# A change to a kernel

A Trainium2 kernel in Tile. Each change is traced through the code before it is run; then its result is given, and at the end why.

## The inputs

From the reference program:

~~~python
D_MODEL = 1024
BATCH = 1
SEQ = 512
DEPTH = 1
GRID_W = 64
CTX_LEN = 256
N_MOD = 6
EPS = 1e-6
RW_HEAD_DIM = 64
RW_HEADS = (D_MODEL // 2) // RW_HEAD_DIM
RW_WIDTH = RW_HEADS * RW_HEAD_DIM
RW_DECAY_LORA = 64
RW_AAA_LORA = 64
RW_GATE_LORA = 128
RW_GN_EPS = 1e-5 * RW_HEAD_DIM
CONV_K = 3
HG_KEY_DIM = 64
HG_VAL_DIM = 64
HG_HEADS = (D_MODEL // 2) // HG_VAL_DIM
HG_KWIDTH = HG_HEADS * HG_KEY_DIM
HG_VWIDTH = HG_HEADS * HG_VAL_DIM
HG_CHUNK = 32
D_MIX = RW_WIDTH + HG_VWIDTH
IN_SPLITS = (RW_WIDTH, RW_WIDTH, RW_WIDTH, 2 * RW_DECAY_LORA, 2 * RW_AAA_LORA, RW_GATE_LORA,
             HG_KWIDTH, HG_KWIDTH, HG_KWIDTH, HG_VWIDTH, HG_VWIDTH)
P_IN = sum(IN_SPLITS)
N_EXPERTS = 64
N_GROUPS = 8
TOPK_GROUPS = 4
TOP_K = 8
D_EXPERT = D_MODEL // 4
D_SHARED = D_MODEL // 4
ROUTE_SCALE = 2.5
MOE_BLOCK = 256
kernel_name = 'hybrid_rwkv7_hgrn2_moe_dit_layer'
~~~

The reference program's inputs, by name, type and shape:

~~~text
x: float32 [1, 512, 1024]
c: float32 [1, 1024]
ctx: float32 [1, 256, 1024]
c_ctx: float32 [1024]
w_mod: float32 [1, 1024, 6144]
b_mod: float32 [1, 6144]
norm1_g: float32 [1, 1024]
norm2_g: float32 [1, 1024]
w_in: float32 [1, 1024, 4480]
rw_conv: float32 [1, 3, 3, 1536]
rw_w0: float32 [1, 2, 512]
rw_w2: float32 [1, 2, 64, 512]
rw_a0: float32 [1, 2, 512]
rw_a2: float32 [1, 2, 64, 512]
rw_g2: float32 [1, 128, 512]
rw_k_k: float32 [1, 512]
rw_k_a: float32 [1, 512]
rw_r_k: float32 [1, 8, 64]
rw_lnx_g: float32 [1, 512]
rw_lnx_b: float32 [1, 512]
hg_lb_logits: float32 [2, 2, 512]
hg_norm_g: float32 [1, 64]
w_out: float32 [1, 1024, 1024]
router_w: float32 [1, 1024, 64]
router_b: float32 [1, 64]
exp_w_gate: float32 [1, 64, 1024, 256]
exp_w_up: float32 [1, 64, 1024, 256]
exp_w_down: float32 [1, 64, 256, 1024]
sh_w_gate: float32 [1, 1024, 256]
sh_w_up: float32 [1, 1024, 256]
sh_w_down: float32 [1, 256, 1024]
final_norm_g: float32 [1024]
~~~

## The kernel

This version passes the check below. Parts that the changes do not touch are left out, as marked.

~~~python
import math
from contextlib import ExitStack
import concourse.bass as bass
import concourse.tile as tile
from concourse import mybir
from concourse._compat import with_exitstack
F32 = mybir.dt.float32
FR = mybir.dt.float32r
BF = mybir.dt.bfloat16
I32 = mybir.dt.int32
U8 = mybir.dt.uint8
AF = mybir.ActivationFunctionType
OP = mybir.AluOpType
PSUM = bass.MemoryType.PSUM
D = 1024
SEQ = 512
CTX = 256
NT = SEQ + CTX
NCH = NT // 64
NCC = CTX // 64
NWL, NWR = 4, 1
LAG = 2
NADD = 6
NP = 4
NONE, NMIX = 18, 10
NTWO = 64 - NP - NONE - 2 * NMIX
OUT = [[('rw', 0), ('hg', 0)], [('rw', 1), ('rw', 2)], [('hg', 1), ('hg', 2)], [('hg', 3), ('rw', 3)]]
PLAN = {'W': (5, 195, 454, 106), 'P': (76, 299, 531, 185), 'E': (31, 271, 489, 172), 'O': (31, 126, 188, 169),
# ... lines 29 to 31 left out
NACC = SEQ + 128
KAPPA = math.exp(-0.5)
EPS = 1e-6
GN_EPS = 64e-5
@with_exitstack
def hybrid_layer(ctx, tc, x, c, xctx, c_ctx, w_mod, b_mod, norm1_g, norm2_g, w_in, rw_conv, rw_w0, rw_w2,
# ... lines 38 to 41 left out
    act, dve, pool, pe = nc.scalar, nc.vector, nc.gpsimd, nc.tensor
    def bc(ap, shape):
        return ap.to_broadcast(shape)
    def dram2(t, off, dims):
        return bass.AP(tensor=t.tensor, offset=t.offset + off, ap=[list(d) for d in dims])
    const = ctx.enter_context(tc.tile_pool(name="const", bufs=1))
    fa = ExitStack()
    psc = [fa.enter_context(tc.tile_pool(name="psA", bufs=1, space=PSUM))]
    def psb(tag, name):
        return psc[0].tile([128, 512], F32, name=name, tag="b" + tag)
    turn = [0]
    def pmm(name):
        turn[0] += 1
        return psb("01"[turn[0] % 2], name)
    def prw(name):
        turn[0] += 1
        return psb("45"[turn[0] % 2], name)
    jp = const.tile([128, 128], I32)
    pool.iota(jp, pattern=[[1, 128]], base=0, channel_multiplier=-1)
    ident = const.tile([128, 128], F32)
    dve.tensor_scalar(ident, jp, 0.0, None, op0=OP.is_equal)
    pidx_i = const.tile([128, 1], I32)
    pool.iota(pidx_i, pattern=[[1, 1]], base=0, channel_multiplier=1)
    pidx = const.tile([128, 1], F32)
    dve.tensor_copy(pidx, pidx_i)
    hm = const.tile([128, 2], F32)
    dve.tensor_scalar(hm[:, 0:1], pidx, 64.0, None, op0=OP.is_lt)
    dve.tensor_scalar(hm[:, 1:2], pidx, 64.0, None, op0=OP.is_ge)
    bones = const.tile([128, 2, 64], F32)
    dve.tensor_copy(bones, bc(hm[:, :, None], [128, 2, 64]))
    bonesf = bones.rearrange("p a b -> p (a b)")
    p64 = const.tile([128, 1], F32)
    dve.scalar_tensor_tensor(p64, hm[:, 1:2], -64.0, pidx, op0=OP.mult, op1=OP.add)
    col_i = const.tile([128, 64], I32)
    pool.iota(col_i, pattern=[[1, 64]], base=0, channel_multiplier=0)
    colf = const.tile([128, 64], F32)
    dve.tensor_copy(colf, col_i)
    rcolf = const.tile([128, 64], F32)
    dve.tensor_scalar(rcolf, colf, -1.0, 63.0, op0=OP.mult, op1=OP.add)
    rp64 = const.tile([128, 1], F32)
    dve.tensor_scalar(rp64, p64, -1.0, 63.0, op0=OP.mult, op1=OP.add)
    mks = const.tile([128, 2, 128], F32)
# ... lines 84 to 94 left out
    for n in (64, 32):
        t = const.tile([128, NT // n, n], BF, name=f"rs{n}")
# ... lines 97 to 100 left out
    for d in range(2):
        m = const.tile([128, 2, 128], U8, name=f"hgm{d}")
        mf = const.tile([128, 128], F32, name="hgmf")
# ... lines 104 to 112 left out
    hp = fh.enter_context(tc.tile_pool(name="hp", bufs=1))
    hTh = hp.tile([128, 8, NT], FR)
    hTl = hp.tile([128, 8, NT], FR)
    wp = fh.enter_context(tc.tile_pool(name="wp", bufs=2, reuse_waits="tile"))
    es = ExitStack()
    mp = es.enter_context(tc.tile_pool(name="mp", bufs=2))
    xp = es.enter_context(tc.tile_pool(name="xp", bufs=6))
    hT = mp.tile([128, 8, NT], F32, name="hT", bufs=1)
    xts = []
    for t in range(6):
        src = xctx if t < 2 else x
        r0 = t if t < 2 else t - 2
        xt = xp.tile([128, D], F32, name="xt")
        nc.sync.dma_start(xt, dram2(src, r0 * 128 * D, [[D, 128], [1, D]]))
        xts.append(xt)
    crow = mp.tile([16, 128], F32, bufs=1)
    for r, t in ((0, c), (8, c_ctx)):
        nc.sync.dma_start(crow[r:r + 8, :], dram2(t, 0, [[128, 8], [1, 128]]))
    ccol = mp.tile([128, 16], F32, bufs=1)
# ... lines 132 to 134 left out
    VR = dict(n1=16, w0=24, a0=32, kk=40, ka=44, rk=48, lg=52, lb=56, hlb=60, bm=76)
    vr, cvr = (mp.tile([128, 128], F32, name=n, bufs=1) for n in ("vr", "cvr"))
    pool.memset(vr, 0.0)
    pool.memset(cvr, 0.0)
    vc, cv = (const.tile([128, 128], F32, name=n) for n in ("vc", "cv"))
    lbt = const.tile([128, 8, 4], F32)
    lo = const.tile([128, 2, 8], F32)
    omka = const.tile([128, 4], F32)
    hgn = cv[:, 108:109]
    def V(name, i=0):
        return vc[:, VR[name] + i:VR[name] + i + 1]
    def vload(r, t, n, off=0):
        nc.gpsimd.dma_start(vr[r:r + n, :], dram2(t, off, [[128, n], [1, 128]]))
# ... lines 148 to 178 left out
    sg16 = const.tile([128, 16], F32)
    act.activation(sg16, ccol, AF.Sigmoid)
    sil = const.tile([128, 8, 32], F32)
# ... lines 182 to 184 left out
    sel = const.tile([128, 2], F32)
    m16 = const.tile([128, 1], F32)
    p32 = const.tile([128, 2], F32)
# ... lines 188 to 195 left out
    bones64 = const.tile([128, 128], F32)
    dve.tensor_scalar(bones64, bonesf, 1.0 / 64.0, None, op0=OP.mult)
    dram = ctx.enter_context(tc.tile_pool(name="dram", bufs=1, space=bass.MemoryType.DRAM))
    def dt(name, shape):
        return dram.tile(list(shape), F32, name=name)
    WCT = {False: 64, True: 128}
    PKW = {lat: 256 + 6 * w + 128 for lat, w in WCT.items()}
# ... lines 203 to 212 left out
    ACC = dt("acc", (NACC, D))
# ... lines 214 to 216 left out
    pers = fy.enter_context(tc.tile_pool(name="pers", bufs=1, side="right"))
    cv_a = pers.tile([128, 2048], F32, tag="y_rw")
    cv_b = pers.tile([128, 2048], F32, tag="y_hg")
    PC = const.tile([128, 4, 2, NCH], F32)
    marks, streams, WAIT = set(), {}, object()
    def need(*keys):
        while not marks.issuperset(keys):
            yield WAIT
    def banks(names):
        names = list(names)
        def get(name):
            names.append(names.pop(0))
            return psb(names[-1], name)
        return get
# ... lines 231 to 237 left out
    def s_weights():
        for i, (m, _) in enumerate(mseq):
            w = wp.tile([128, 8, 128], F32, name="w_raw", bufs=1)
# ... lines 241 to 244 left out
            wh = wp.tile([128, 8, 128], FR, name="w_hi")
            wl = wp.tile([128, 8, 128], FR, name="w_lo", bufs=2)
# ... lines 247 to 253 left out
    modc = const.tile([128, 16, 2], F32)
    with es:
        ssx = const.tile([128, 6, 2], F32)
        for t in range(6):
            sq = xp.tile([128, D], F32, name="sq", bufs=2)
# ... lines 259 to 271 left out
        for m in range(4):
# ... lines 273 to 275 left out
            for h in range(2):
                wm = mp.tile([128, 4, 512], F32, name="wm", bufs=4)
# ... lines 278 to 282 left out
            mr = mp.tile([128, 512], F32, name="mr")
# ... lines 284 to 287 left out
        for _ in range(6):
# ... lines 289 to 324 left out
    def rev(ap):
        return ap[:, ::-1]
    def step_chunk(n, d):
        if d == 0:
            return n
        return NCC - 1 - n if n < NCC else NCH - 1 - (n - NCC)
    def tok_major(src, dst, alloc):
        for g0, g1 in ((0, 4), (4, 6)):
            pt = alloc("p_tok")
            for g in range(g0, g1):
                pe.transpose(pt[:, (g - g0) * 128:(g - g0) * 128 + 128], src[:, g * 128:g * 128 + 128], ident)
            yield
            act.activation(dst[:, g0:g1].rearrange("p g v -> p (g v)"), pt[:, 0:(g1 - g0) * 128], AF.Copy)
            yield
    fq, fr, fv = ExitStack(), ExitStack(), ExitStack()
    fc0 = ExitStack()
    cpa = fc0.enter_context(tc.tile_pool(name="cpa", bufs=1, side="right", reuse_waits="tile"))
    y_0 = cpa.tile([128, SEQ], F32)
    xq = fq.enter_context(tc.tile_pool(name="xq", bufs=1, side="right", reuse_waits="tile"))
    rwc = fr.enter_context(tc.tile_pool(name="rwc", bufs=1, side="right"))
    pp = fr.enter_context(tc.tile_pool(name="pp", bufs=1, side="right", reuse_waits="tile"))
    xa = fr.enter_context(tc.tile_pool(name="xa", bufs=1, side="right", reuse_waits="tile"))
    cvp = fv.enter_context(tc.tile_pool(name="cvp", bufs=1, side="right", reuse_waits="tile"))
    w2p = rwc.tile([128, 512], F32)
    a2p = rwc.tile([128, 512], F32)
    for t, s in ((w2p, rw_w2), (a2p, rw_a2)):
        nc.sync.dma_start(t, dram2(s, 0, [[512, 128], [1, 512]]))
    twd = rwc.tile([128, NT], F32)
    adt = rwc.tile([128, NT], F32)
    spread = rwc.tile([12, 6, 128], F32)
    spi = cvp.tile([12, 6, 2, 64], I32, tag="vtk")
# ... lines 356 to 367 left out
        def v_(tap):
            dy, dx = divmod(tap, 3)
            return rw_[:, dy:dy + 8, dx:dx + 64]
# ... lines 371 to 400 left out
    def turned(src, dst):
        vtk = cvp.tile([128, NT // 128, 128], F32, name="vtk")
        yield from tok_major(src, vtk, pse)
        nc.sync.dma_start(dst, vtk)
        yield
    def s_evac():
        n = [0, 0]
        def out_(k):
            marks.update({('lc'[k], n[k]), ('out', sum(n))})
            n[k] += 1
        def evac(dst, pl, pcx, func=AF.Copy):
            act.activation(dst[:, CTX:], pl, func)
            out_(0)
            act.activation(dst[:, 0:CTX], pcx, func)
            out_(1)
# ... lines 416 to 422 left out
        sgd = cvp.tile([128, SEQ], F32, name="sgd", tag="vtk")
# ... lines 424 to 426 left out
        for j in range(4):
# ... lines 428 to 430 left out
            gt = cvp.tile([128, SEQ], F32, name="gt", tag="hgs", bufs=1)
# ... lines 432 to 435 left out
        for j, kind in porder:
            if kind == 'rw':
                if j >= 2:
                    yield from need(('bonus', j - 2))
                dst = [pp.tile([128, n_], F32, name=nm, bufs=2) for nm, n_ in (("kT", NT), ("rT", SEQ), ("vT", NT))]
# ... lines 441 to 448 left out
            for k, sc_ in ((0, 0.125), (1, 1.0)):
# ... lines 450 to 452 left out
                qg = cvp.tile([128, NT], F32, name="hgs", bufs=1)[:, 0:SEQ]
# ... lines 454 to 460 left out
            for k in range(3):
                i += 1
                yield from need(('proj', i))
                t = cvp.tile([128, NT], F32, name="hgs", bufs=1)
# ... lines 465 to 473 left out
    def rw_head(j):
        kT = st_[j]["kT"]
        sq = pp.tile([128, NT], F32, name="sqk", tag="b_")
# ... lines 477 to 482 left out
        rn = pp.tile([128, 12], F32, name="rn")
# ... lines 484 to 492 left out
        r12 = pp.tile([12, 128], F32, name="r12")
        dve.tensor_copy(r12, pn[0:12, 0:128])
        yield
        kk = pp.tile([128, NT], F32, name="kk")
# ... lines 497 to 506 left out
    def rw_gates(j, d):
# ... lines 508 to 510 left out
        sg = pp.tile([128, NT], F32, name="sg")
        a_ = pp.tile([128, NT], F32, name="asig")
# ... lines 513 to 525 left out
        b_ = pp.tile([128, NT], F32, name="b_")
# ... lines 527 to 529 left out
        px = pp.tile([128, NCH, 65], F32, name="pext")
# ... lines 531 to 538 left out
        if d == 0:
            if j:
                yield from need(('bonus', j - 1))
            st_[j]["msum"] = pp.tile([128, SEQ], F32, name="msum")
# ... lines 543 to 547 left out
    def rw_oper(j, d):
# ... lines 549 to 551 left out
        bk = xa.tile([128, NCH, 128], F32, name="BK")
        ar = xa.tile([128, NCH, 128], F32, name="AR")
        parts = ((0, NCH),) if d == 0 else ((0, NCC), (NCC, NCH))
        def st(t, q0, flip):
            v = t[:, c0:c1, q0:q0 + 64] if d == 0 else t[:, c0:c1, q0:q0 + 64][:, ::-1]
            return v[:, :, ::-1] if flip else v
# ... lines 558 to 571 left out
    def s_oper():
        for j in range(4):
            yield from need(('cols', j, 0))
            yield from rw_head(j)
            if j >= 2:
                yield from need(('bonus', j - 2))
            for d in range(2):
                yield from rw_gates(j, d)
                yield from need(('cols', j, 1), *([('scores', j - 1 + d, 1 - d)] if j or d else []))
                yield from rw_oper(j, d)
    def pk(j, lat, f0, f1, rows=slice(0, 128)):
        t = PK_d[j, lat]
        n = t.shape[0]
        W = PKW[lat]
        return bass.AP(tensor=t.tensor, offset=t.offset + rows.start * W + f0,
                       ap=[[W, rows.stop - rows.start], [128 * W, n], [1, f1 - f0]])
    def blk(t, d, q):
        return bass.AP(tensor=t.tensor, offset=t.offset + (d * 2 + q) * NCH * 2 * 1024,
                       ap=[[32, 32], [1024, 2 * NCH], [1, 32]])
    def rw_scores(j, d):
        bk, ar = st_[j]["ops"]
        SA = st_[j]["SA"]
        rd = slice(64 * d, 64 * d + 64)
        for n in range(0, NCH, 4):
# ... lines 596 to 599 left out
            st = xq.tile([128, 4, 2, 2, 64], F32, name="SC")
# ... lines 601 to 622 left out
        for n in range(0, NCH, 4):
# ... lines 624 to 629 left out
            kb = xq.tile([128, 4, 128], F32, name="KBs", bufs=2)
# ... lines 631 to 636 left out
    def rw_bonus(j):
        msum, rT, vT = (st_[j][n] for n in ("msum", "rT", "vT"))
        dve.scalar_tensor_tensor(msum, msum, V('rk', j), rT, op0=OP.mult, op1=OP.mult)
        yield
        pb = pss("p_bon")
        pe.matmul(pb, bonesf, msum, start=True, stop=True)
        yield
        dve.tensor_tensor(msum, pb, vT[:, CTX:], OP.mult)
        yield
        nc.sync.dma_start(BN_d[j], msum)
        marks.add(('bonus', j))
        yield
    def s_scores():
        for j in range(4):
            if j > 1:
                yield from need(('merged', j - 2))
            st_[j]["SA"] = xq.tile([128, NCH, 2, 64], F32, name="SA", bufs=2)
            for d in range(2):
                yield from need(('oper', j, d))
                yield from rw_scores(j, d)
            yield from need(('cols', j, 2))
            yield from rw_bonus(j)
    def rw_inverse(j):
        SA = st_[j]["SA"]
# ... lines 661 to 666 left out
        X = xq.tile([96, 32, 32], F32, name="X")
        nc.sync.dma_start(X.rearrange("p s t -> p (s t)"), lb_in)
        Y = xq.tile([96, 32, 32], F32, name="Y")
# ... lines 670 to 673 left out
        for t in range(31, 0, -1):
            tmp = xq.tile([96, 256], F32, name="tmpi")
# ... lines 676 to 689 left out
        NH = NCH // 2
        T1 = xq.tile([128, NCH, 2, 32], F32, name="T1", tag="Y")
# ... lines 692 to 695 left out
        W1 = xq.tile([128, NCH, 2, 32], F32, name="W1", tag="X")
# ... lines 697 to 722 left out
    def s_inverse():
        for j in range(4):
            yield from need(('scores', j, 1))
            yield from rw_inverse(j)
    def head_norm(sq, bank, eps):
        if 'sp8' not in nrm:
            yield from need(('scores', 3, 1))
            si = xq.tile([8, 4, 2, 64], I32, name="si", tag="KBs", bufs=2)
            pool.iota(si, pattern=[[2, 4], [1, 2], [0, 64]], base=0, channel_multiplier=-1)
            nrm['sp8'] = xq.tile([8, 4, 128], F32, name="sp8", tag="SC")
# ... lines 733 to 736 left out
        rr = xq.tile([128, 136], F32, name="rr", tag="KBs", bufs=2)
# ... lines 738 to 753 left out
    def rw_chain(j, bank, cp):
        S = None
# ... lines 756 to 759 left out
        def loads(n):
            if n >= NCH:
                return
            if n % 2 == 0:
                Wv = loaded['W', n // 2] = cp("Wv", [128, 2, 2, 128], n // 2)
                for d in range(2):
                    ap = bass.AP(tensor=v.tensor, offset=v.offset + step_chunk(n, d) * 8192,
                                 ap=[[128, 64], [8192 - 16384 * d, 2], [1, 128]])
                    nc.sync.dma_start(Wv[64 - 64 * d:128 - 64 * d, :, d, :], ap)
            T = loaded[n] = cp("pkt", [128, PKW[True]], n)
            lat = n >= NCC
            lastload[j] = nc.sync.dma_start(T[:, 0:PKW[lat]], PK_d[j, lat][n - NCC if lat else n])
        loads(0)
        yield
        for n in range(NCH):
# ... lines 775 to 780 left out
            T = loaded[n]
            AR = [T[:, 256 + w * d:256 + w * d + w] for d in range(2)]
            SC = T[:, 256 + 2 * w:256 + 6 * w].rearrange("p (d a h t) -> p d a h t", d=2, h=2, t=64)
            TT = T[:, 256 + 6 * w:384 + 6 * w].rearrange("p (h t) -> p h t", h=2)
            W = loaded['W', n // 2][:, n % 2]
# ... lines 786 to 798 left out
            if n and not last:
                SP = cp("SP", [128, 2, 128], n)
# ... lines 801 to 842 left out
            if not last:
                S = Sn
        marks.add(('scan', j))
        yield
    def rw_out(j, pl, psn):
        bon = pl.tile([128, SEQ], F32, name="bon")
        nc.sync.dma_start(bon, BN_d[j])
        act.activation(bon, bon, AF.Identity, bias=V('lb', j))
        gt = pl.tile([128, SEQ], F32, name="gte")
# ... lines 852 to 859 left out
        sq = xq.tile([128, SEQ], F32, name="gsq", tag="KBs", bufs=2)
# ... lines 861 to 869 left out
    def s_rwout(pl, psn):
        for j in range(4):
            yield from rw_out(j, pl, psn)
    def chain_tiles(pl):
        return lambda tag, shape, n: pl.tile(shape, F32, name=tag, bufs=1 if tag == "SP" else 2)
    def inverse_tiles():
        big = {}
        def get(tag, shape, n):
            if tag == "pkt":
                big['T', n] = xq.tile([128, shape[1] + 256], F32, name="pktS", tag="SA", bufs=2)
                return big['T', n][:, 0:shape[1]]
            if tag == "Wv":
                big['W', n] = xq.tile([128, 896], F32, name="WvR", tag="XY"[n % 2])
# ... lines 883 to 891 left out
    def s_chain(js, b, cp):
        bank = psb(b, "p_chain")
        for j in js:
            yield from need(('merged', j), *(['second'] if j else []))
            yield from rw_chain(j, bank, cp)
    def y_of(kind, j):
        return (y_0 if j == 0 else y_rw[:, j]) if kind == 'rw' else y_hg[:, j], j if kind == 'rw' else 4 + j
    def hgrn_pair(j, hq, psg):
        NG6 = NT // 128
        qg = hq.tile([128, 2, SEQ], F32, name="qg")
        nc.sync.dma_start(qg, QG_d[j])
        Vt = hq.tile([128, NG6, 128], F32, name="Vt")
# ... lines 904 to 907 left out
        for d in range(2):
            sp = hq.tile([128, NT], F32, name="sp")
            nc.sync.dma_start(sp, FG_d[j, d])
            yield
            cf = hq.tile([128, NT], F32, name="cf")
            kf = hq.tile([128, NT], F32, name="kf")
# ... lines 914 to 930 left out
            e1 = hq.tile([128, 16, 32], F32, name="e1")
            dve.tensor_tensor(e1, cl, bc(cum[:, 8:24, mid:mid + 1], [128, 16, 32]), OP.subtract)
            ke = hq.tile([128, 24, 32], F32, name="ke")
            pool.tensor_tensor(ke, bc(cum[:, :, end:end + 1], [128, 24, 32]), cum, OP.subtract)
            yield
            k0 = hq.tile([128, 16, 32], F32, name="k0")
            act.activation(k0, e1, AF.Exp, scale=-1.0)
            act.activation(e1, e1, AF.Exp)
            Dc = hq.tile([128, 24], F32, name="Dc")
            act.activation(Dc, cum[:, :, end], AF.Exp)
            qe = hq.tile([128, 16, 32], F32, name="qe")
# ... lines 942 to 951 left out
            pre = hq.tile([128, NG6, 4], F32, name="pre")
            suf = hq.tile([128, NG6, 4], F32, name="suf")
            Dg = hq.tile([128, NG6], F32, name="Dg")
# ... lines 955 to 967 left out
            k2 = hq.tile([128, 4, 2, 32], F32, name="k2")
            q2 = hq.tile([128, 4, 2, 32], F32, name="q2")
            pool.tensor_copy(k2[:, :, odd, :], ke4[:, 2:, ksec + odd, :])
            pool.tensor_copy(q2[:, :, 1 - odd, :], qe4[:, :, qsec + 1 - odd, :])
            Pg = hq.tile([128, 4, 2, 128], F32, name="Pg")
# ... lines 973 to 978 left out
            k3 = hq.tile([128, 24, 32], F32, name="k3", tag="sp")
            dve.tensor_tensor(k3, ke, bc(suf.rearrange("p g n -> p (g n)")[:, :, None], [128, 24, 32]), OP.mult)
            yield
            k3t = hq.tile([128, NG6, 128], F32, name="k3t", tag="cf")
            yield from tok_major(k3.rearrange("p a b -> p (a b)"), k3t, psg)
            q3 = hq.tile([128, 16, 32], F32, name="q3")
            dve.tensor_tensor(q3, qe, bc(pre[:, 2:].rearrange("p g n -> p (g n)")[:, :, None], [128, 16, 32]), OP.mult)
            st = hq.tile([128, NG6, 128], F32, name="hst", tag="kf")
# ... lines 987 to 1052 left out
        osq = hq.tile([128, SEQ], F32, name="osq", tag="e1")
# ... lines 1054 to 1062 left out
    def s_hgrn(js, hq, psg):
        for j in js:
            yield from need(('hg', j))
            yield from hgrn_pair(j, hq, psg)
    def s_mod(psm):
        wms = []
        def loads(i):
            if i < 32:
                m, n, h = 4 + i // 4, i // 2 % 2, i % 2
                wm = mo.tile([128, 4, 256], F32, name="wm2", bufs=3)
                nc.sync.dma_start(wm, dram2(w_mod, m * 512 + n * 256 + h * 512 * 6144,
                                            [[6144, 128], [128 * 6144, 4], [1, 256]]))
                wms.append(wm)
# ... lines 1076 to 1078 left out
        def store():
            while rows_:
                m, row = rows_.pop()
                lastload['mod'] = nc.sync.dma_start(MR_d[:, (m - 4) * 512:(m - 3) * 512], row)
                marks.add(('mod', m))
        rows_ = []
        for m in range(4, 12):
# ... lines 1086 to 1096 left out
            mr = mo.tile([128, 512], F32, name="mr2")
# ... lines 1098 to 1102 left out
            row = mo.tile([1, 512], F32, name="mrow")
# ... lines 1104 to 1108 left out
    def bcast_row(dst, t, off, n):
        nc.sync.dma_start(dst, dram2(t, off, [[0, 128], [1, n]]))
    def out_rows(w, kind, j):
        r = y_of(kind, j)[1]
        nc.sync.dma_start(w, dram2(w_out, r * 128 * D, [[D, 128], [1, D]]))
        return w
    def s_out(pl, psm):
# ... lines 1116 to 1118 left out
        zt = pl.tile([128, D], F32, name="zt", tag="wo", bufs=2)
# ... lines 1120 to 1125 left out
        g1r = pl.tile([128, D], F32, name="g1r")
        bcast_row(g1r, MR_d, 0, D)
        gb = pl.tile([128, D], F32, name="gb", tag="wo", bufs=2)
# ... lines 1129 to 1132 left out
        for group in OUT:
            ws = []
            for kind, j in group:
                if group is OUT[-1]:
                    w = hq.tile([128, D], F32, name="wol", tag=("qg", "Pg")[len(ws)])
                else:
                    yield from need(('y' + kind, j))
                    w = pl.tile([128, D], F32, name="wo", bufs=2)
# ... lines 1141 to 1154 left out
    live, steps = set(), {'W': 6}
    start = tc.cur_priority
    def run(done, waiting=""):
        names = list(streams)
        live.update(names)
        while True:
            stuck = set()
            for s in names:
# ... lines 1163 to 1177 left out
                else:
                    steps[s] = k + 1
            if not live & set(done) and stuck.issuperset(waiting):
                return
    streams.update(W=sw, P=s_proj(), E=s_evac(), O=s_oper(), S=s_scores(), I=s_inverse(),
                   A=s_chain((0, 2), "7", chain_tiles(cpa)))
# ... lines 1184 to 1186 left out
    y_rw = pers.tile([128, 4, SEQ], F32, name="y_rw", tag="y_rw")
    y_hg = pers.tile([128, 4, SEQ], F32, name="y_hg", tag="y_hg")
    fz, fo = ExitStack(), ExitStack()
    cpb = fz.enter_context(tc.tile_pool(name="cpb", bufs=1, side="right", reuse_waits="tile"))
    no = fz.enter_context(tc.tile_pool(name="no", bufs=1, side="right", reuse_waits="tile"))
    hq = fz.enter_context(tc.tile_pool(name="hq", bufs=1, side="right", reuse_waits="tile"))
    cvp = fv.enter_context(tc.tile_pool(name="cvp2", bufs=1, side="right", reuse_waits="tile"))
# ... lines 1194 to 1201 left out
    x1p = ctx.enter_context(tc.tile_pool(name="x1p", bufs=1, reuse_waits="tile"))
    x1 = x1p.tile([128, 4, D], F32, name="x1")
    hq2 = fo.enter_context(tc.tile_pool(name="hq2", bufs=1, reuse_waits="tile"))
    mo = fo.enter_context(tc.tile_pool(name="mo", bufs=1, reuse_waits="tile"))
    uo = fo.enter_context(tc.tile_pool(name="uo", bufs=1, reuse_waits="tile"))
    streams.update(K=s_hgrn((2, 3), hq2, banks("01")), M=s_mod(banks("2")), U=s_out(uo, banks("42")),
                   C=s_chain((3,), "3", inverse_tiles()))
# ... lines 1209 to 1216 left out
    psc[0] = ctx.enter_context(tc.tile_pool(name="psC", bufs=1, space=PSUM, reuse_waits="tile"))
    late = ctx.enter_context(tc.tile_pool(name="late", bufs=1, reuse_waits="tile"))
    B2, BP = NONE, NONE + 3
    BM = BP + NTWO // 2
    BS = BM + NMIX
    R2 = NONE + NMIX
    RM = R2 + NTWO
    NBLK = BS + NP
    io = const.tile([128, 256], F32, tag="mks")
    RP = late.tile([128, 4, 64], F32)
    RV = late.tile([128, 4, 64, 6], BF)
    bpr = late.tile([128, 2], F32)
    nbp = late.tile([128, 1], F32)
    identr = late.tile([128, 128], FR)
    dve.tensor_copy(identr, ident)
    g2r = late.tile([128, D], F32)
    esr = late.tile([1, 64], I32)
    xrow = late.tile([1, 128], I32)
    wl = ctx.enter_context(tc.tile_pool(name="wl", bufs=NWL, reuse_waits="tile"))
    fc = ExitStack()
    lc = fc.enter_context(tc.tile_pool(name="lc", bufs=1, reuse_waits="tile"))
    lw = fc.enter_context(tc.tile_pool(name="lw", bufs=2, reuse_waits="tile"))
    lh = fc.enter_context(tc.tile_pool(name="lh", bufs=2, reuse_waits="tile"))
    fs = ExitStack()
    wsh = fs.enter_context(tc.tile_pool(name="wsh", bufs=1, side="right", reuse_waits="tile"))
    ls = fs.enter_context(tc.tile_pool(name="ls", bufs=1, side="right", reuse_waits="tile"))
    flight = []
    def load(er, pl):
        wgu = pl.tile([128, 2, 2048], F32, name="wgu")
        wd = pl.tile([128, 2048], F32, name="wd")
        for dst, src in ((wgu[:, 0], exp_w_gate), (wgu[:, 1], exp_w_up), (wd, exp_w_down)):
            v = src.rearrange("o e a b -> (o e) (a b)")
            i = nc.sync.dma_start(dst, v[bass.ds(er, 1), :].rearrange("o (p f) -> (o p) f", p=128)).ins
            if len(flight) >= LAG:
                tc.add_manual_dep(i, flight[-LAG].name, mybir.DependencyInfo(
                    mybir.DependencyClass.Sync, mybir.DependencyReason.DATA), reason="loads in flight")
            flight.append(i)
        return wgu, wd, i
# ... lines 1255 to 1257 left out
    rw_t = lc.tile([128, 8, 64], F32)
    nc.sync.dma_start(rw_t, dram2(router_w, 0, [[512, 128], [64, 8], [1, 64]]))
    rb_t = lc.tile([128, 64], F32)
    bcast_row(rb_t, router_b, 0, 64)
    shgu = wsh.tile([128, 2, 2048], F32, name="wgu")
    nc.sync.dma_start(shgu[:, 0], dram2(sh_w_gate, 0, [[2048, 128], [1, 2048]]))
    nc.sync.dma_start(shgu[:, 1], dram2(sh_w_up, 0, [[2048, 128], [1, 2048]]))
    shd = wsh.tile([128, 2048], F32, name="wd")
    nc.sync.dma_start(shd, dram2(sh_w_down, 0, [[2048, 128], [1, 2048]]))
    s2c = late.tile([128, 8], F32)
    sh2c = late.tile([128, 8], F32)
    n2c = lc.tile([128, 3, 8], F32)
# ... lines 1270 to 1276 left out
    gb = lh.tile([128, D], F32, name="gb2", tag="h2")
# ... lines 1278 to 1282 left out
    h2Ts = [pers.tile([128, 8, 256], F32, name=f"h2T{i}", tag=g) for i, g in enumerate(("y_hg", "y_rw"))]
    iota64 = colf
    io_i = lh.tile([128, 256], I32, name="io_i", tag="h2")
    pool.iota(io_i, pattern=[[1, 256]], base=1, channel_multiplier=0)
    pool.tensor_copy(io, io_i)
    trig = lc.tile([128, 8, 8], F32)
    tri_i = lc.tile([128, 8, 8], I32)
    pool.iota(tri_i, pattern=[[1, 8], [-1, 8]], base=0, channel_multiplier=0)
    dve.tensor_scalar(trig, tri_i, 0.0, None, op0=OP.is_gt)
    tris = lc.tile([128, 128], BF)
    dve.tensor_scalar(tris, jp, 0.0, None, op0=OP.is_ge)
    ones = late.tile([128, 128], BF)
    dve.memset(ones, 1.0)
    Ms = ls.tile([128, 4, 2, 64], BF)
    tokid = lc.tile([128, 4], I32)
# ... lines 1298 to 1304 left out
    def pst(tag, n, name, w=512):
        return psc[0].tile([128, w], F32, name=name, tag=tag, bufs=n)
    bank = pst("at", 1, "p_bank")
    psm = {"at": [bank[:, 0:256]], "li": [bank[:, 256:384], bank[:, 384:512]]}
    def pss_(tag, name):
        psm[tag].append(psm[tag].pop(0))
        return psm[tag][-1]
    def modulate(dst, pt, h, eng=act):
        for kt in range(4 * h, 4 * h + 4):
            v = pt[:, (kt - 4 * h) * 128:(kt - 4 * h) * 128 + 128]
            if eng is act:
                act.activation(dst[:, kt, :], v, AF.Identity, scale=s2c[:, kt:kt + 1], bias=sh2c[:, kt:kt + 1])
            else:
                dve.tensor_scalar(dst[:, kt, :], v, s2c[:, kt:kt + 1], sh2c[:, kt:kt + 1], op0=OP.mult, op1=OP.add)
    def strips(halves):
        n = max(r.stop - r.start for r, _, _ in halves)
        n = n if n in (64, 128) else 32
        return [(slice(a, a + n), a - r.start, lhs, w) for r, lhs, w in halves for a in range(r.start, r.stop, n)]
    def ffn_in(halves, pl):
        pg = pst("gu", 2, "p_gu")
        for kt in range(8):
            for r, o, lhs, w in strips(halves):
                pe.matmul(pg[r], lhs(kt)[:, o:o + r.stop - r.start], w[0][:, :, kt * 256:kt * 256 + 256],
                          start=(kt == 0), stop=(kt == 7))
        return pg
    def ffn_out(pg, halves, pl, tag="at", nb=2):
        sl = pl.tile([128, 256], F32, name="sl", bufs=nb)
        act.activation(sl, pg[:, 0:256], AF.Silu)
        av = pl.tile([128, 2, 128], F32, name="av", bufs=nb)
        dve.tensor_tensor(av.rearrange("s t p -> s p t"), sl.rearrange("s (p t) -> s p t", t=2),
                          pg[:, 256:512].rearrange("s (p t) -> s p t", t=2), OP.mult)
        pt = pss_(tag, "p_at") if tag == "at" else pst(tag, 2, "p_at")
        for t in range(2):
            pe.transpose(pt[:, t * 128:t * 128 + 128], av[:, t, :], ident)
        at = pl.tile([128, 256], F32, name="at", bufs=nb)
        act.activation(at, pt[:, 0:256], AF.Copy)
        py = [pst("py", 3, "p_y0"), pst("py", 3, "p_y1")]
# ... lines 1342 to 1348 left out
    for t in range(4):
        ts = slice(t * 128, t * 128 + 128)
        h2 = lh.tile([128, 8, 128], F32, name="h2")
        ss = lw.tile([128, 2], F32, name="ss2")
# ... lines 1353 to 1369 left out
    pT = [const.tile([128, 2, 128], F32, name=f"pT{i}", tag=f"rs{n}") for i, n in enumerate((64, 32))]
    for t0 in (0, 2):
        t2 = range(t0, t0 + 2)
        sc = lw.tile([128, 2, 64], F32, name="sc")
        sv = lw.tile([128, 2, 64], F32, name="sv", bufs=1)
        m8 = lw.tile([128, 16, 8], F32, name="m8")
# ... lines 1376 to 1382 left out
        gs = lw.tile([128, 2, 8], F32, name="gs")
        m84 = m8.rearrange("p (t g) k -> p t g k", t=2)
        dve.tensor_tensor(gs, m84[:, :, :, 0], m84[:, :, :, 1], OP.add)
        c1 = lw.tile([128, 2, 8, 8], F32, name="c1", bufs=1)
        c2 = lw.tile([128, 2, 8, 8], F32, name="c2", bufs=1)
# ... lines 1388 to 1392 left out
        gm = lw.tile([128, 2, 2, 8], F32, name="gm", bufs=1)
# ... lines 1394 to 1396 left out
        sm = lw.tile([128, 2, 64], F32, name="sm", bufs=1)
# ... lines 1398 to 1401 left out
        t8 = lw.tile([128, 2, 8], F32, name="t8")
        mr_ = lw.tile([128, 2, 64], F32, name="mrep", bufs=1)
# ... lines 1404 to 1408 left out
        for t in t2:
            pgt = lw.tile([128, 2, 64], F32, name="pgt")
            gsum = lw.tile([128, 1], F32, name="gsum")
# ... lines 1412 to 1430 left out
    pre = const.tile([128, 2, 64], F32, tag="bones")
    pcol = ls.tile([128, 2], F32)
# ... lines 1433 to 1437 left out
    cntr, keyr = (late.tile([128, 64], F32, name=n) for n in ("cntr", "keyr"))
# ... lines 1439 to 1441 left out
    keyc = late.tile([128, 1], F32)
    dve.tensor_tensor(keyc, pcn[:, 64:65], pcol[:, 0:1], OP.mult)
    dve.scalar_tensor_tensor(keyc, keyc, 64.0, pcol[:, 1:2], op0=OP.mult, op1=OP.subtract)
    G = ls.tile([128, 64], BF)
    rankc = ls.tile([128, 1], F32)
    dve.tensor_scalar(G, keyr, keyc, None, op0=OP.is_gt)
    dve.tensor_reduce(rankc, G, mybir.AxisListType.X, OP.add)
    P = ls.tile([128, 64], F32)
# ... lines 1450 to 1453 left out
    def by_columns(cols, name):
        pg = [pst("py", 3, name + str(i))[:, 0:256].rearrange("p (t f) -> p t f", t=4) for i in range(2)]
        for t in range(4):
            for i, r in enumerate((slice(0, 64), slice(64, 128))):
                pe.matmul(pg[i][:, t], pT[t // 2][r, t % 2], cols[r], start=True, stop=True)
        return pg
    prg = by_columns(P, "p_rg")
    gf = const.tile([128, 4, 64], F32, tag="sil")
    act.activation(gf, prg[1], AF.Copy)
    dve.tensor_copy(RP, prg[0])
    def parts3(dst, g):
        for i in range(3):
            dve.tensor_copy(dst[..., 3 + i], g)
            if i < 2:
                dve.tensor_tensor(g, g, dst[..., 3 + i], OP.subtract)
    parts3(RV, gf)
    def lists(parts, rp=RP, rv=RV):
        sel = late.tile([128, 4, 128], BF, name="sel", bufs=3)
# ... lines 1472 to 1479 left out
        lv = late.tile([128, 8], F32, name="lv", bufs=4)
        dve.tensor_reduce(lv[:, 0:6], pl_[:, 0:24].rearrange("p (t f) -> p f t", t=4), mybir.AxisListType.X, OP.add)
        dve.scalar_tensor_tensor(lv[:, 6:7], lv[:, 2:3], nbp, lv[:, 0:1], op0=OP.mult, op1=OP.add)
        li = late.tile([128, 2], I32, name="li", bufs=4)
        dve.scalar_tensor_tensor(li, bc(lv[:, 6:7], [128, 2]), lv[:, 1:2], bpr, op0=OP.add, op1=OP.add)
        dve.tensor_reduce(lv[:, 7:8], lv[:, 3:6], mybir.AxisListType.X, OP.add)
        return li, lv[:, 7:8]
    h64 = lambda a, b: [(a, slice(0, 64)), (b, slice(64, 128))]
    kinds = [[[([(r, full)], BS + r - 64 + NP)] for r in range(64 - NP, 64)],
# ... lines 1489 to 1494 left out
    kinds = [list(k) for k in kinds[1:]]
    final = [kinds[1].pop() for _ in range(NADD + 1)]
    nk = [len(k) for k in kinds]
    while any(kinds):
        order.append(max((k for k in zip(kinds, nk) if k[0]), key=lambda k: len(k[0]) / k[1])[0].pop(0))
    blocks = [(parts, b, i == 0) for group in order + final for i, (parts, b) in enumerate(group)]
    listed = []
    def next_list():
        if len(listed) < len(blocks):
            parts, b, _ = blocks[len(listed)]
            s0 = 128 if B2 <= b < BP else 0
            listed.append(lists([(r, s0, s_.stop - s_.start) for r, s_ in parts]))
    for _ in range(2):
        next_list()
    for t in range(4):
        hv = [(full, (lambda kt, t=t: h2Ts[t // 2][:, kt, t % 2 * 128:t % 2 * 128 + 128]), (shgu, shd))]
        with tc.issue_after(sig.ins):
            py = ffn_out(ffn_in(hv, ls), hv, ls, "pt", 1)
        for n in range(2):
            cs_ = slice(n * 512, n * 512 + 512)
            dve.tensor_tensor(x1[:, t, cs_], x1[:, t, cs_], py[n], OP.add)
    fc.close()
    def row():
        return mw.tile([128, D], F32, name="row", bufs=2)
    def add_rows(py, g, ix, b=None):
        yo = row()
        for n in range(2):
            cs_ = slice(n * 512, n * 512 + 512)
            dve.scalar_tensor_tensor(yo[:, cs_], py[n], g, g2r[:, cs_], op0=OP.mult, op1=OP.mult)
        if b is not None:
            pool.dma_start(Y_d[1 + b * 128:129 + b * 128, :], yo)
            return
        pool.indirect_dma_start(out=ACC, in_=yo, in_offset=None, compute_op=OP.add,
                                out_offset=bass.IndirectOffsetOnAxis(ap=ix, axis=0))
    fs.close()
    fy.close()
    fd = ExitStack()
    wr = fd.enter_context(tc.tile_pool(name="wr", bufs=NWR, side="right", reuse_waits="tile"))
    mw = fd.enter_context(tc.tile_pool(name="mw", bufs=2, reuse_waits="tile"))
    for n, b in (("xT", 2), ("xg", 3)):
        mw.tile([128, D], F32, name=n, bufs=b)
    nload = [0]
    last = []
    def expert(r):
        with tc.issue_after(last[-1]) if last else ExitStack():
            return nc.sync.value_load(esr[0:1, r:r + 1], min_val=0, max_val=63)
    def weights(r):
        if r >= 64 - NP:
            return sload[r - 64 + NP][0:2]
        pl = wl if nload[0] % (NWL + NWR) else wr
        nload[0] += 1
        *w, i = load(expert(r), pl)
        last.append(i)
        return w
    nfetch = [0]
    def fetch(tok):
        xg = mw.tile([128, D], FR, name="xg", bufs=3)
        if nfetch[0] < 3:
            pool.memset(xg.bitcast(F32), 0.0)
        nfetch[0] += 1
        pool.indirect_dma_start(out=xg.bitcast(F32), out_offset=None, in_=H2_d[0:SEQ],
                                in_offset=bass.IndirectOffsetOnAxis(ap=tok, axis=0),
                                bounds_check=SEQ - 1, oob_is_err=False)
        return xg
    def front(xg):
        xT = mw.tile([128, 8, 128], F32, name="xT")
        for h in range(2):
            pt = psc[0].tile([128, 512], FR, name="p_xg", tag="pt", bufs=2)
            for q in range(4):
                kt = h * 4 + q
                pe.transpose(pt[:, q * 128:q * 128 + 128], xg[:, kt * 128:kt * 128 + 128], identr)
            modulate(xT, pt.bitcast(F32), h)
        return xT
    def slot_rows():
        cb = mw.tile([128, 2, 64], F32, name="cb", tag="av")
        v = mw.tile([128, 4, 64], F32, name="vrow", tag="at")
        w = mw.tile([128, 4, 64], F32, name="wrow", tag="at")
        pool.memset(cb, 0.0)
        early = [(r, i * 128 + s_.start, s_.stop - s_.start, B2 <= b < BP)
                 for i, (parts, b, _) in enumerate(blocks[:-NADD]) for r, s_ in parts]
        for r, o, n, two in early:
            if not two:
                pool.memset(cb[:, 0, r:r + 1], float(o))
                pool.memset(cb[:, 1, r:r + 1], float(n))
# ... lines 1579 to 1598 left out
        m8 = mw.tile([128, 4, 8], F32, name="mrow", bufs=1)
        for t in range(4):
            dve.max(m8[:, t], v[:, t])
        ix = mw.tile([128, 4, 8], I32, name="irow", bufs=1)
        dve.tensor_copy(ix, m8)
        return ix
    picked = []
    def pick(j, y):
        pool.indirect_dma_start(out=y, out_offset=None, in_=Y_d,
                                in_offset=bass.IndirectOffsetOnAxis(ap=irow[:, j // 8, j % 8:j % 8 + 1], axis=0))
        picked.append((j // 8, y))
    def add_picked():
        for t, y in picked:
            dve.tensor_tensor(x1[:, t], x1[:, t], y, OP.add)
        picked.clear()
    def pick_more(big):
        ys = [mw.tile([128, D], F32, name="yg", bufs=3) for _ in range(3)]
        if big:
            pl = wl if nload[0] % (NWL + NWR) else wr
            nload[0] += 1
            w = pl.tile([128, 4, D], F32, name="yg4", tag="wgu"), pl.tile([128, 2, D], F32, name="yg2", tag="wd")
            ys += [v[:, q] for v in w for q in range(v.shape[1])]
        for y in ys:
            if npick[0] < 32:
                pick(npick[0], y)
                npick[0] += 1
    npick = [0]
    def back(pg, halves, g, ix, b=None):
        add_rows(ffn_out(pg, halves, mw), g, ix, b)
    pend = None
    def overflow():
        GT = mw.tile([64, 64], BF, name="GT", bufs=1)
        dve.tensor_scalar(GT, keyr[0:64], keyc[0:64], None, op0=OP.is_lt)
        pcap = pss_("li", "p_cap")
        pe.matmul(pcap[:, 0:64], ones[0:64], GT, start=True, stop=True)
        cap = mw.tile([128, 64], F32, name="cap", tag="sl")
        cap2 = mw.tile([128, 64], F32, name="cap2", tag="sl")
# ... lines 1636 to 1639 left out
        dve.tensor_scalar(cap, cap, 32.0, None, op0=OP.add)
        sc4 = row().rearrange("p (a b) -> p a b", a=4)
        scan = sc4[:, 0:3]
        fl = scan[:, 0].rearrange("p (q e) -> p q e", q=4)
        vx = row().rearrange("p (a b) -> p a b", a=2)
        vl = vx[:, 0].rearrange("p (a q e) -> p a q e", a=2, q=4)
        cu = scan[:, 1]
# ... lines 1647 to 1656 left out
        L2 = mw.tile([128, 3], F32, name="L2", bufs=1)
        for i in range(2):
            vf = vl[:, i].rearrange("p q e -> p (q e)")
            dve.tensor_tensor(vf, vf, flf, OP.mult)
            dve.scalar_tensor_tensor(vf, cu, pidx, vf, op0=OP.is_equal, op1=OP.mult, accum_out=L2[:, i:i + 1])
        dve.tensor_reduce(L2[:, 2:3], flf, mybir.AxisListType.X, OP.add)
        px_ = pss_("li", "p_l2")
        pe.transpose(px_[0:3, 0:128], L2, ident)
        L2t = const.tile([3, 128], I32, tag="cv")
# ... lines 1666 to 1671 left out
        onef = const.tile([128, 128], F32, tag="bones64")
        with tc.issue_after(panchor.ins):
            pool.memset(onef, 1.0)
        px_ = pss_("li", "p_px")
        pe.matmul(px_, onef, dg.rearrange("p a i -> p (a i)"), start=True, stop=True)
        PX = mw.tile([128, 64], F32, name="PX", tag="av")
        dve.tensor_scalar(PX, px_[:, 0:64], p64, None, op0=OP.is_equal)
        offr = mw.tile([128, 64], F32, name="offr", tag="av")
        dve.tensor_copy(offr, px_[:, 64:128])
# ... lines 1681 to 1686 left out
    held = {}
    N1 = len(blocks) - 5
    fetched = [fetch(l[0][:, 0:1]) for l in listed]
    for i, ((parts, b, first), (li, g)) in enumerate(zip(blocks, listed)):
        if i == 2:
            overflow()
        if i == 4:
            irow = slot_rows()
        if first and i <= N1:
            held = {}
        for r, _ in parts if i < N1 else [q for ps, _, _ in blocks[N1 if i == N1 else -1:(-1 if i == N1 else None)]
                                           for q in ps] if i < N1 + 2 else []:
            if r not in held:
                held[r] = weights(r)
        next_list()
        if i + 2 < len(blocks):
            fetched.append(fetch(listed[i + 2][0][:, 0:1]))
        xT = front(fetched[i])
        hv = [(s_, (lambda kt, xT=xT, s_=s_: xT[:, kt, s_]), held[r]) for r, s_ in parts]
        pg = ffn_in(hv, mw)
        if pend:
            back(*pend)
        pend = (pg, hv, g, li[:, 1:2], i if i < len(blocks) - NADD else None)
        if i >= N1:
            add_picked()
            pick_more(i > N1)
    fr = mw.tile([128, D], F32, name="fr", tag="yg", bufs=3)
    bcast_row(fr, final_norm_g, 0, D)
    back(*pend)
    add_picked()
    def extra(i):
        er = nc.sync.value_load(xrow[0:1, bass.ds(i, 1)], min_val=0, max_val=63)
        lx = mw.tile([128, 4, 2], F32, name="lx", bufs=1)
        nc.sync.dma_start(lx, X_d[:, bass.ds(i * 8, 8)].rearrange("p (t f) -> p t f", f=2))
        rv = mw.tile([128, 4, 1, 6], BF, name="rv", bufs=1)
        dve.tensor_copy(rv, RV[:, :, 0:1])
        parts3(rv, lx[:, :, 1:2])
        li, g = lists([(0, 0, 128)], lx, rv)
        xT, w = front(fetch(li[:, 0:1])), load(er, wr)[0:2]
        hv = [(full, lambda kt: xT[:, kt, :], w)]
        back(ffn_in(hv, mw), hv, g, li[:, 1:2])
    nx = nc.values_load(xrow[0:1, 64:65], min_val=0, max_val=64)
    with tc.For_i(0, nx) as i:
        extra(i)
    of = out.rearrange("b s d -> (b s) d")
    for t in range(4):
        ts = slice(t * 128, t * 128 + 128)
        at = mw.tile([128, D], F32, name="acct", tag="xg", bufs=3) if t < 2 else row()
        nc.sync.dma_start(at, ACC[ts, :])
        (pool if t == 2 else dve).tensor_tensor(at, at, x1[:, t], OP.add)
        sq = mw.tile([128, D], F32, name="sq3", tag="xT")
        ss = mw.tile([128, 2], F32, name="ss3")
        act.activation(sq, at, AF.Square, accum_out=ss[:, 0:1])
        dve.tensor_scalar(ss[:, 0:1], ss[:, 0:1], 1.0 / D, EPS, op0=OP.mult, op1=OP.add)
        act.activation(ss[:, 1:2], ss[:, 0:1], AF.Sqrt)
        dve.reciprocal(ss[:, 1:2], ss[:, 1:2])
        dve.scalar_tensor_tensor(at, at, ss[:, 1:2], fr, op0=OP.mult, op1=OP.mult)
        nc.sync.dma_start(of[ts, :], at)
    fd.close()
_INS = ['x', 'c', 'ctx', 'c_ctx', 'w_mod', 'b_mod', 'norm1_g', 'norm2_g', 'w_in', 'rw_conv', 'rw_w0', 'rw_w2',
# ... lines 1747 to 1749 left out
def kernel(**inputs):
# ... lines 1751 to 1755 left out
    for name in _INS:
        a = np.ascontiguousarray(inputs[name])
        arrays[f"in_{name}_dram"] = a
        args.append(nc.dram_tensor(f"in_{name}_dram", a.shape, mybir.dt.from_np(a.dtype), kind="ExternalInput").ap())
    args.append(nc.dram_tensor("out_0_dram", (1, SEQ, D), F32, kind="ExternalOutput").ap())
# ... lines 1761 to 1765 left out
~~~

## The check

Each version is built for the chip and then run in the instruction-level simulator with its race detector on. The run must end, and the outputs must be finite and agree with the reference within bounds. A version can fail by a data race, a semaphore race, a deadlock, NaN or inf, wrong values, a read of memory that it has not written, or a refusal by the build. The simulator fills memory that was never written with NaN and refuses most reads of bytes that still belong to an earlier tile. Tile gives a tile its slot at its first write; tiles of one tag take their slots in the order in which the code first writes them, while other ready work may be reordered; a deadlock over slots is found when the kernel is built. The race detector takes semaphore waits and drains, with what follows from them, as order. Queue order serves between TensorE's matmuls and transposes, except in the row-tile case below; on another engine it does not order a compute instruction's write after an earlier compute instruction's read, whatever the distance. It also counts as data races, when nothing orders them, two engines on one PSUM bank and 32-partition quadrant, reads included; two matmuls from different row tiles of one tiling mode into one bank and quadrant; and two Pool instructions in which different Q7 cores both read or both write the same 16 partitions, the cores being counted from each operand's start partition. A wait on an engine's compute instruction covers its earlier compute instructions. Most reads of SBUF or PSUM bytes last written under another tensor's name are refused, padding included.

## Change 1, to the kernel above

~~~diff
--- before.py
+++ after.py
@@ -21,6 +21,7 @@
 NWL, NWR = 4, 1
 LAG = 2
 NADD = 6
+NSUM = 2
 NP = 4
 NONE, NMIX = 18, 10
 NTWO = 64 - NP - NONE - 2 * NMIX
@@ -1517,10 +1518,13 @@
     def row():
         return mw.tile([128, D], F32, name="row", bufs=2)
     def add_rows(py, g, ix, b=None):
-        yo = row()
+        yo = row() if b != -1 else spare[0][:, 1] if not sums else spare[1][:, 3]
         for n in range(2):
             cs_ = slice(n * 512, n * 512 + 512)
             dve.scalar_tensor_tensor(yo[:, cs_], py[n], g, g2r[:, cs_], op0=OP.mult, op1=OP.mult)
+        if b == -1:
+            sums.append((yo, ix))
+            return
         if b is not None:
             pool.dma_start(Y_d[1 + b * 128:129 + b * 128, :], yo)
             return
@@ -1602,7 +1606,7 @@
         ix = mw.tile([128, 4, 8], I32, name="irow", bufs=1)
         dve.tensor_copy(ix, m8)
         return ix
-    picked = []
+    picked, sums, spare = [], [], []
     def pick(j, y):
         pool.indirect_dma_start(out=y, out_offset=None, in_=Y_d,
                                 in_offset=bass.IndirectOffsetOnAxis(ap=irow[:, j // 8, j % 8:j % 8 + 1], axis=0))
@@ -1611,13 +1615,16 @@
         for t, y in picked:
             dve.tensor_tensor(x1[:, t], x1[:, t], y, OP.add)
         picked.clear()
-    def pick_more(big):
+    def pick_more(i):
         ys = [mw.tile([128, D], F32, name="yg", bufs=3) for _ in range(3)]
-        if big:
+        if i > N1:
             pl = wl if nload[0] % (NWL + NWR) else wr
             nload[0] += 1
             w = pl.tile([128, 4, D], F32, name="yg4", tag="wgu"), pl.tile([128, 2, D], F32, name="yg2", tag="wd")
-            ys += [v[:, q] for v in w for q in range(v.shape[1])]
+            spare.append(w[(1, 0)[len(spare)]] if i > N1 + 2 else None)
+            ys += ([w[0][:, q] for q in range(1 if i == len(blocks) - 1 else 4)]
+                   + [w[1][:, q] for q in range(2 if i == N1 + 1 or i == N1 + 2 else 0)])
+            spare[:] = [v for v in spare if v is not None]
         for y in ys:
             if npick[0] < 32:
                 pick(npick[0], y)
@@ -1706,14 +1713,25 @@
         pg = ffn_in(hv, mw)
         if pend:
             back(*pend)
-        pend = (pg, hv, g, li[:, 1:2], i if i < len(blocks) - NADD else None)
+        pend = (pg, hv, g, li[:, 1:2], i if i < len(blocks) - NADD else None if i < len(blocks) - NSUM else -1)
         if i >= N1:
             add_picked()
-            pick_more(i > N1)
-    fr = mw.tile([128, D], F32, name="fr", tag="yg", bufs=3)
+            pick_more(i)
+    fr = spare[1][:, 2]
     bcast_row(fr, final_norm_g, 0, D)
     back(*pend)
     add_picked()
+    ones_of = []
+    for (yo, ix), nm in zip(sums, ("sum0", "sum1")):
+        tf = mw.tile([128, 1], F32, name=nm + "t", bufs=1)
+        dve.tensor_copy(tf, ix)
+        dve.tensor_scalar(tf, tf, 1.0, None, op0=OP.add)
+        o = len(ones_of) * 512
+        m = spare[0][:, 0, o:o + 512].rearrange("p (a b) -> p a b", a=2)
+        for h in range(2):
+            dve.tensor_scalar(tf, tf, -256.0 * h, None, op0=OP.add)
+            dve.tensor_scalar(m[:, h], io, tf, None, op0=OP.is_equal)
+        ones_of.append(m)
     def extra(i):
         er = nc.sync.value_load(xrow[0:1, bass.ds(i, 1)], min_val=0, max_val=63)
         lx = mw.tile([128, 4, 2], F32, name="lx", bufs=1)
@@ -1731,9 +1749,15 @@
     of = out.rearrange("b s d -> (b s) d")
     for t in range(4):
         ts = slice(t * 128, t * 128 + 128)
-        at = mw.tile([128, D], F32, name="acct", tag="xg", bufs=3) if t < 2 else row()
+        at = mw.tile([128, D], F32, name="acct", tag="xg", bufs=3) if t < 3 else spare[1][:, 1]
         nc.sync.dma_start(at, ACC[ts, :])
         (pool if t == 2 else dve).tensor_tensor(at, at, x1[:, t], OP.add)
+        for n in range(2):
+            po = pst(*(("py", 3), ("gu", 2), ("pt", 2))[(2 * t + n) % 3], "p_sum")
+            for i, (yo, _) in enumerate(sums):
+                pe.matmul(po, ones_of[i][:, t // 2, t % 2 * 128:t % 2 * 128 + 128], yo[:, n * 512:n * 512 + 512],
+                          start=(i == 0), stop=(i == len(sums) - 1))
+            dve.tensor_tensor(at[:, n * 512:n * 512 + 512], at[:, n * 512:n * 512 + 512], po, OP.add)
         sq = mw.tile([128, D], F32, name="sq3", tag="xT")
         ss = mw.tile([128, 2], F32, name="ss3")
         act.activation(sq, at, AF.Square, accum_out=ss[:, 0:1])
~~~

### Trace

1. Hunks in order.
 - `NSUM = 2`, a new constant.
 - `add_rows`: for `b == -1` the destination is `spare[0][:, 1]` or `spare[1][:, 3]`, and `(yo, ix)` goes to `sums` with no DMA.
 - `picked, sums, spare` lists.
 - `pick_more(i)`: chooses how many rows of `yg4` (tag `wgu`) and `yg2` (tag `wd`) are picked into, and keeps two tiles.
 - Main loop: `pend` carries -1 for the last two blocks. `fr` becomes `spare[1][:, 2]` instead of a `yg` tile.
 - One-hot matrices in `spare[0][:, 0]`, with `tf` tiles in `mw`.
 - Tail: `acct` for t<3, `spare[1][:, 1]` for t=3, matmuls into PSUM tags `py`, `gu`, `pt`, and a DVE add.

2. Pick counts, with L = len(blocks) and N1 = L-5. The calls are i = L-5 to L-1.
 - i=L-5 gives 3.
 - i=L-4 (N1+1) gives 3+4+2 = 9, and i=L-3 (N1+2) also gives 9.
 - i=L-2 gives 3+4 = 7.
 - i=L-1 gives 3+1 = 4.
 - The sum is 3+9+9+7+4 = 32, which matches `if npick[0] < 32`. No pick is lost.

3. What `spare` holds. `i > N1 + 2` means i >= L-2. At L-4 and L-3 a None is appended and filtered away. At L-2, `len(spare)` is 0, so `w[1]` = `yg2` [128,2,D] is kept. At L-1 the length is 1, so `w[0]` = `yg4` [128,4,D] is kept. Indices 0 and 1 of `spare[0]`, and 0 to 3 of `spare[1]`, are in range.

4. When `add_rows` uses them. Block L-2 is handed to `back(*pend)` in iteration L-1, before that iteration's `pick_more`. By then `spare[0]` exists and `sums` is empty, so `spare[0][:, 1]` is taken. Block L-1 is handled after the loop with `sums` of length 1, so `spare[1][:, 3]` is taken. Other calls give b = i or None and use `row()`. `extra` calls `back` with b None, so its indirect add into ACC stays.

5. Row overlap. In `spare[1]`, row 0 is a pick, row 1 the t=3 accumulator, row 2 `fr` and row 3 the second sum. In `spare[0]`, row 0 holds the one-hots at columns 0:512 and 512:1024, and row 1 the first sum. Nothing overlaps, and no pick lands in `yg2` of L-2 because the `2 if` condition gives 0 there.

6. Could a kept tile sit in `wr`, which has one slot and which `load(er, wr)` in the `For_i` needs? The tiles live to the end of the kernel, so that would be a deadlock.
 - `nload` counts experts loaded through `weights`, ranks below 64-NP = 60.
 - The constants partition them as NONE 18 + 2*NMIX 20 + NTWO 22 = 60. Each is loaded once while its group is held; the group lists are partly left out.
 - All loads are made by i=N1+1, and that iteration's load precedes its `pick_more`.
 - Big picks therefore use counts 60, 61, 62, 63. `60 % 5` is 0, giving `wr`; 61, 62 and 63 give `wl`.
 - The `wr` tiles of L-4 are read for the last time by `add_picked` at L-3, so `extra` can take `wr`. The kept tiles (62 and 63) are in `wl`, which nothing allocates later.

7. Slots inside `wl`, 4 per tag. The last expert loads there are 56 to 59, for blocks L-4 to L-1.
 - `wd`: `yg2` of 61 takes the slot of 56. `yg2` of 62 is first written in `back` at i=L-1 and can take that of 57, whose last reader is `ffn_out` of block L-3 at i=L-2. The `yg2` of 63 is never written, so it takes no slot.
 - `wgu`: 61, 62 and 63 follow 56, 57 and 58, whose last readers are `ffn_in` of L-4, L-3 and L-2. All precede the pick in question.
 No write waits on something behind it.

8. Does any read hit bytes not written under its name? `yo` is filled in two halves of 512 by DVE. `m[:, h]` for h=0,1 fills 512 columns for each sum, so row 0 is full. `fr` is filled by `bcast_row`; `spare[1][:, 1]` is filled by the ACC load before it is read. All closed by printed lines.

9. The index arithmetic. `io` was made by `pool.iota(io_i, ... base=1)`, so it holds 1..256. `tf` = ix+1; h=0 adds 0 and matches tokens 0..255; h=1 adds -256 and matches 256..511. For t, `t // 2` selects the half and `t % 2 * 128` the columns: t=0 gives half 0 columns 0:128, t=3 gives half 1 columns 128:256, tokens 384..511. No later printed tile takes tag `mks`, so `io` stands.

10. Padding slots. Their index is made in the partly left-out `lists`. ACC has `NACC = SEQ + 128` rows and tokens are read from `ACC[ts, :]` below 512, so padding fits rows 512 and up, where no one-hot matches. A zero times NaN would spread now, since these rows were never read back before. `fetch` zeroes the first three `xg` slots and later ones keep earlier token rows, so `py` and the product with `g` are finite.

11. Lifetime of `ix`. `li` has bufs=4. The last list, L-1, is made at i=L-3, and the live ones then are L-4 to L-1. `tf` copies `ix` before the `For_i` body allocates another `li`. If default tags made both `tf` tiles share one slot, the first is dead before the second is written, so either reading is safe.

12. Matmuls. lhsT is [128 slots, 128 tokens] F32, rhs [128, 512] F32, and the output is one full bank. `start` is on i=0 and `stop` on i=1, one group per bank. The Trainium skill's PSUM page says the first matmul of a group clears the written bits and the next accumulates, which gives the two-block sum. Tags `py` 3, `gu` 2, `pt` 2 with the `at` bank make 8 banks, with unchanged counts. The DVE add has one PSUM input, which is legal.

13. Tail tiles. `acct` for t=0,1,2 takes the three `xg` slots; the fetches' last readers are transposes before this. For t=2 Pool adds `x1` to SBUF `at`, then DVE adds `po`; Tile tracks both accesses and places the wait. For t=3, `at` and `fr` are different rows of one tile.

14. Contributions. Blocks L-6 to L-3 still accumulate into ACC, earlier ones go through `Y_d`, and the last two go by matmul. Each is counted once. `slot_rows` still uses `blocks[:-NADD]`, matching b = i below L-6. Mask sums in fp32 keep accuracy. Space grows only by two [128,1] tiles, while the unseen total cannot be formed.

15. Weighing. No fault was found. The riskiest access is keeping `spare` across the `For_i` that loads through `wr`; it is closed by `pl = wl if nload[0] % (NWL + NWR) else wr` at counts 62 and 63. What remains is the unseen group list and padding index. The forecast is that the version passes.

Verdict before the run: it passes the check (chance of passing: 85 in 100).

### Result

The version passed the check. It also gave the right result on a Trainium2 chip.

## Why change 1 passed

A near version deadlocked:

~~~text
DeadlockException: Deadlock detected!
Tile row_12916 (needed by I-12823, BassTileLoopBlock from kernel.py::1746) is waiting for a slot of tag 'row' (without tag= or offset=, a tile's tag is its name) of pool 'mw' (bufs=2); all of that tag's slots are held by row_12746, row_12788.
If the tiles on a line above must be live at the same time, raise bufs= for their tag or give some of them another tag.
  line 1784, in kernel: with tile.TileContext(nc) as tc:
~~~

From that version to this one:

~~~diff
--- before.py
+++ after.py
@@ -1519,5 +1519,5 @@
         return mw.tile([128, D], F32, name="row", bufs=2)
     def add_rows(py, g, ix, b=None):
-        yo = row()
+        yo = row() if b != -1 else spare[0][:, 1] if not sums else spare[1][:, 3]
         for n in range(2):
             cs_ = slice(n * 512, n * 512 + 512)
@@ -1727,5 +1727,6 @@
         dve.tensor_copy(tf, ix)
         dve.tensor_scalar(tf, tf, 1.0, None, op0=OP.add)
-        m = spare[0][:, len(ones_of), 0:512].rearrange("p (a b) -> p a b", a=2)
+        o = len(ones_of) * 512
+        m = spare[0][:, 0, o:o + 512].rearrange("p (a b) -> p a b", a=2)
         for h in range(2):
             dve.tensor_scalar(tf, tf, -256.0 * h, None, op0=OP.add)
~~~

The easiest place to break is the life of the last two expert outputs. Both must survive from `back(*pend)` until the matmuls in the tail, and `with tc.For_i(0, nx) as i:` stands between. Its `extra(i)` calls `back` with `b` None, so `add_rows` takes `row()`, a tag with `bufs=2`.

The near version took `yo = row()` for the kept sums too. Both slots stayed held by tiles whose readers come after the loop. Its message names exactly this: `row_12916`, needed by the `BassTileLoopBlock`, waits while `row_12746` and `row_12788` hold all slots. The message does not name their roles, but the two kept sums are the last tiles of that tag written before the loop, and the repair takes only them out of `row()`.

The passing line `spare[0][:, 1] if not sums else spare[1][:, 3]` puts them in tiles of pool `wl`, which nothing allocates later. The one-hots accordingly share row 0 at columns 0 and 512. With 60 expert loads, the four large pick allocations use counts 60 to 63; 60 goes to `wr`, and the kept 62 and 63 go to `wl`, so `load(er, wr)` also finds its slot.

The deciding rule, from the message and the code, is that a tile whose reader has to come after a loop keeps its slot through it, so the tags allocated inside need a free one.

The trace in hindsight. The forecast was right. Steps 4 and 6 decided it: step 4 noted that only -1 uses `spare` while `extra` keeps `row()`, and step 6 carried slot lifetimes across the loop and counted 60 to 63. 

The trace asked the loop question of `wr` in step 6 and of `li` in step 11; it never counted the two `row` slots, which is where the near version failed. The recounts hold: 3+9+9+7+4 is 32, and PSUM uses 3+2+2+1, or 8 banks. The step 6 load count rested partly on left-out group lists, and step 10 on left-out lines of `lists`. The pass and the right chip result settle both doubts for these inputs; other routings were not run.

To carry over. When a change defers the reading of a tile until after a Tile loop, count the slots of that tile's tag against every allocation of the same tag inside the loop body, including those reached through shared helpers.
